# A change to a kernel

A Trainium2 kernel in raw Bass. Each change is traced through the code before it is run; then its result is given, and at the end why.

## The inputs

From the reference program:

~~~python
D_MODEL = 1024
BATCH = 1
SEQ = 2048
DEPTH = 1
CTX_LEN = 256
GRID_W = 64
CONV_WIDTH = 512
HGRN_WIDTH = 512
MIX_WIDTH = CONV_WIDTH + HGRN_WIDTH
HGRN_HEAD_DIM = 128
HGRN_HEADS = HGRN_WIDTH // HGRN_HEAD_DIM
CONV_K = 31
CONV_PAD = (CONV_K - 1) // 2
CHUNK = 64
N_EXPERTS = 16
EXPERT_FF = D_MODEL
CAPACITY_FACTOR = 2
N_MOD = 6
EPS = 1e-6
OFF_CONV_A = 0
OFF_CONV_B = OFF_CONV_A + CONV_WIDTH
OFF_Q = OFF_CONV_B + CONV_WIDTH
OFF_I = OFF_Q + HGRN_WIDTH
OFF_FF = OFF_I + HGRN_WIDTH
OFF_FB = OFF_FF + HGRN_WIDTH
OFF_G = OFF_FB + HGRN_WIDTH
IN_COLS = OFF_G + HGRN_WIDTH
kernel_name = 'hymba_conformer_hgrn2_ecmoe_dit'
_drawn_inputs = setup_inputs
def setup_inputs(seed: int = 0) -> dict:
    key = jax.random.key(seed)
    ks = jax.random.split(key, 21)
    f32 = jnp.float32
    def nrm(k, shape, scale):
        return jax.random.normal(k, shape, f32) * scale
    return {
        'x': nrm(ks[0], (BATCH, SEQ, D_MODEL), 1.0),
        'c': nrm(ks[1], (BATCH, D_MODEL), 1.0),
        'ctx': nrm(ks[2], (BATCH, CTX_LEN, D_MODEL), 1.0),
        'c_ctx': nrm(ks[3], (D_MODEL,), 1.0),
        'ada_w': nrm(ks[4], (DEPTH, D_MODEL, N_MOD * D_MODEL), D_MODEL ** -0.5),
        'ada_b': nrm(ks[5], (DEPTH, N_MOD * D_MODEL), 0.02),
        'norm1_g': 1.0 + nrm(ks[6], (DEPTH, D_MODEL), 0.02),
        'w_in': nrm(ks[7], (DEPTH, D_MODEL, IN_COLS), D_MODEL ** -0.5),
        'conv_taps': nrm(ks[8], (DEPTH, CONV_K, CONV_WIDTH), CONV_K ** -0.5),
        'conv_bias': nrm(ks[9], (DEPTH, CONV_WIDTH), 0.02),
        'conv_ln_g': 1.0 + nrm(ks[10], (DEPTH, CONV_WIDTH), 0.02),
        'conv_ln_b': nrm(ks[11], (DEPTH, CONV_WIDTH), 0.02),
        'hgrn_lb_logits': nrm(ks[12], (DEPTH + 1, 2, HGRN_WIDTH), 0.5),
        'hgrn_norm_g': 1.0 + nrm(ks[13], (DEPTH, HGRN_WIDTH), 0.02),
        'w_out': nrm(ks[14], (DEPTH, MIX_WIDTH, D_MODEL), MIX_WIDTH ** -0.5),
        'norm2_g': 1.0 + nrm(ks[15], (DEPTH, D_MODEL), 0.02),
        'router_w': nrm(ks[16], (DEPTH, D_MODEL, N_EXPERTS), D_MODEL ** -0.5),
        'w_gate': nrm(ks[17], (DEPTH, N_EXPERTS, D_MODEL, EXPERT_FF), D_MODEL ** -0.5),
        'w_up': nrm(ks[18], (DEPTH, N_EXPERTS, D_MODEL, EXPERT_FF), D_MODEL ** -0.5),
        'w_down': nrm(ks[19], (DEPTH, N_EXPERTS, EXPERT_FF, D_MODEL), EXPERT_FF ** -0.5),
        'final_g': 1.0 + nrm(ks[20], (D_MODEL,), 0.02),
    }
def setup_inputs(seed=0):
    import zlib
    import numpy as np
    out = dict(_drawn_inputs(seed))
    spreads = {}
    factors = {'ctx': 6.908,
     'c_ctx': 5.569,
     'norm1_g': 2.703,
     'conv_bias': 16.882,
     'conv_ln_g': 34.736,
     'conv_ln_b': 38.463,
     'hgrn_norm_g': 13.742,
     'final_g': 8.747,
     'norm2_g': 8.0}
    for name, (base, spread) in spreads.items():
        noise = np.random.default_rng([zlib.crc32(name.encode()), seed]).standard_normal(out[name].shape)
        drawn = base * np.exp(spread * noise) if base else spread * noise
        out[name] = __import__('jax').numpy.asarray(drawn.astype(out[name].dtype))
    for name, factor in factors.items():
        out[name] = (out[name] * factor).astype(out[name].dtype)
    return out
~~~

## The kernel

This version passes the check below. Parts that the changes do not touch are left out, as marked.

~~~python
from contextlib import ExitStack
import concourse.bass as bass
from concourse import mybir
F32 = mybir.dt.float32
BF16 = mybir.dt.bfloat16
I32 = mybir.dt.int32
U32 = mybir.dt.uint32
ACT = mybir.ActivationFunctionType
ALU = mybir.AluOpType
AX = mybir.AxisListType
P = 128
D = 1024
# ... lines 13 to 565 left out
def heads_stage(nc, K, I, scr):
# ... lines 567 to 605 left out
    with nc.cleanup_on_exit(), ExitStack() as ctx:
# ... lines 607 to 677 left out
        def there(i, prev, cur, nxt):
            return prev if i < 0 else cur if i < NU else nxt
        def due(h, i, after, prev, cur):
            if cur and 0 <= i - after < NSEG:
                return [(h, i - after)]
            if prev and 0 <= i + NU - after < NSEG:
                return [(h - 1, i + NU - after)]
            return []
        with nc.Block() as block:
            @block.sync
            def _(sp):
# ... lines 689 to 722 left out
                def one(h, prev, cur, nxt):
                    if nxt:
                        load_w(h + 1)
                    if prev:
# ... lines 727 to 736 left out
            def _(pool):
# ... lines 738 to 792 left out
                def one(h, prev, cur, nxt):
                    for i in steps(cur):
                        if there(i + 1, prev, cur, nxt):
                            decay_k(h, i + 1)
                        for r, j in due(h, i, 10, prev, cur):
                            normed(r, j)
                        if there(i + 2, prev, cur, nxt):
                            keep(h, i + 2)
                        for r, j in due(h, i, 12, prev, cur):
                            low(r, j)
                heads(pool, one)
            @block.scalar
            def _(act):
                wait(act, lb_ok, 1)
                nc.scalar.activation(lbd[:], lbd[:], ACT.Tanh, scale=0.5).then_inc(lb_ok, 1)
                def split(h, d):
                    wait(act, w_in[d], h * 16 + 16)
                    wait(act, pj_ps, U(h, d - 1))
                    nc.scalar.activation(whi[:, d], wst[:, d], ACT.Copy).then_inc(w_hi, 1)
                def gate(h, i):
                    h, i = at(h, i)
                    p, n = i % 2, size(i)
                    wait(act, pj_ps, U(h, i) + 1)
                    wait(act, kk_ok, U(h, i - 1))
                    wait(act, lf_ok, U(h, i - 1))
                    nc.scalar.activation(G[:, p, 0:n], pj[:, 0:n], ACT.Tanh, scale=0.5).then_inc(th_ok, 1)
                def logs(h, i):
                    h, i = at(h, i)
                    p, n = i % 2, size(i)
                    wait(act, f_ok, U(h, i) + 1)
                    wait(act, at_ps, X(h, i - 1))
                    wait(act, qi_ok, X(h, i - 1))
                    nc.scalar.activation(E[:, p, 0:n], G[:, p, 0:n], ACT.Ln).then_inc(lf_ok, 1)
                def exps(h, i):
                    h, i = at(h, i)
                    p, n, nt = i % 2, size(i), tiles(i)
                    real = UNITS[i][1] >= 0
                    wait(act, d_ok, U(h, i) + 1)
                    if real:
                        nc.scalar.activation(E[:, p, 0:n], B[:, p, 0:n], ACT.Exp).then_inc(ee_ok, 1)
                        wait(act, ee_ok, X(h, i) + 1)
                    nc.scalar.activation(B[:, p, 0:n], B[:, p, 0:n], ACT.Exp, scale=-1.0).then_inc(eb_ok, 1)
                    wait(act, s_ok, U(h, i) + 1)
                    wait(act, kd_ok, U(h, i - 1))
                    wait(act, kx_ok, X(h, i - 1) * 3)
                    wait(act, qi_ok, X(h, i - 1))
                    wait(act, ch_ok, C(h, i - 1))
                    w = SMW if real else 9
                    nc.scalar.activation(se[:, p, 0:nt, 0:w], sm[:, p, 0:nt, 0:w], ACT.Exp).then_inc(es_ok, 1)
                def turn(h, i):
                    h, i = at(h, i)
                    p, n = i % 2, size(i)
                    wait(act, kt_ps, U(h, i) + 1)
                    wait(act, u_ps, U(h, i - 1))
                    nc.scalar.activation(KT[:, p, 0:n], pk[:, 0:n], ACT.Copy).then_inc(kt_ok, 1)
                def squares(r, j):
                    wait(act, o_ok, r * NX + AFTER - 1 + j)
                    if j >= 2:
                        wait(act, ms_ps, r * NSEG + j - 1)
                    nc.scalar.activation(sqb[:, j % 2], of[:, j], ACT.Square).then_inc(osq_ok, 1)
                def mean_log(r, j):
                    wait(act, ms_ps, r * NSEG + j + 1)
                    if j >= 2:
                        wait(act, y_ok, r * NSEG + j - 1)
                    nc.scalar.activation(rsb[:, j % 2], pm[:], ACT.Ln, bias=K["eps"][:, 0:1]).then_inc(ln_ok, 1)
                def inverse_root(r, j):
                    wait(act, ln_ok, r * NSEG + j + 1)
                    nc.scalar.activation(rsb[:, j % 2], rsb[:, j % 2], ACT.Exp, scale=-0.5).then_inc(rs_ok, 1)
                def half_tanh(r, j):
                    wait(act, g_in, r * 16 + 16)
                    if j >= 2:
                        wait(act, hm_ok, r * NSEG + j - 1)
                    nc.scalar.activation(tg[:, j % 2], gT[:, seg(j)], ACT.Tanh, scale=0.5).then_inc(tg_ok, 1)
                def cast(r, j):
                    wait(act, hm_ok, r * NSEG + j + 1)
                    wait(act, m_out[j % 2], r * 64 + 32 * (j // 2) + 16)
                    nc.scalar.activation(mh[:, j % 2], of[:, j], ACT.Copy).then_inc(hmh_ok, 1)
                split(0, 0)
                split(0, 1)
                gate(0, 0)
                logs(0, 0)
                gate(0, 1)
# ... lines 875 to 903 stand in the diff
                wait(dve, hpar_in, 48)
                wait(dve, m_out[0], 16)
                wait(dve, m_out[1], 16)
                nc.vector.tensor_tensor(lbd[:], lbr[:, 0], lbr[:, 1], ALU.subtract).then_inc(lb_ok, 1)
                wait(dve, lb_ok, 2)
                nc.vector.tensor_scalar(gh[:], lbd[:], -0.25, 0.25, ALU.mult, ALU.add).then_inc(lb_ok, 1)
                nc.vector.tensor_scalar(gb[:], lbd[:], 0.25, 0.75, ALU.mult, ALU.add).then_inc(lb_ok, 1)
                nc.vector.tensor_scalar(ng[:], ng[:], 0.5, None, ALU.mult).then_inc(lb_ok, 1)
                wait(dve, lb_ok, 5)
                wait(dve, msk_ok, 5)
                def split(h, d):
                    wait(dve, w_hi, h * 2 + d + 1)
                    nc.vector.tensor_tensor(wlo[:, d], wst[:, d], whi[:, d], ALU.subtract).then_inc(w_lo, 1)
                def constants(h, d):
                    nc.vector.tensor_copy(lh[:, d, 0:1], gh[:, d, bass.ds(h, 1)]).then_inc(hd_ok, 1)
                    nc.vector.tensor_copy(lh[:, d, 1:2], gb[:, d, bass.ds(h, 1)]).then_inc(hd_ok, 1)
                def forget(h, i):
                    h, i = at(h, i)
                    p, n, d = i % 2, size(i), UNITS[i][0]
                    wait(dve, th_ok, U(h, i) + 1)
                    if i < 2:
                        wait(dve, hd_ok, h * 4 + 2 * i + 2)
                    nc.vector.tensor_scalar(G[:, p, 0:n], G[:, p, 0:n], lh[:, d, 0:1], lh[:, d, 1:2], ALU.mult,
                                            ALU.add).then_inc(f_ok, 1)
                def sums(h, i):
                    h, i = at(h, i)
                    p, n, nt, d = i % 2, size(i), tiles(i), UNITS[i][0]
                    mid, end = (CH // 2 - 1, P - 1) if d == 0 else (CH // 2, 0)
                    wait(dve, lf_ok, U(h, i) + 1)
                    wait(dve, kh_ok, U(h, i - 1))
                    way = slice(0, n) if d == 0 else slice(n - 1, None, -1)
                    nc.vector.tensor_tensor_scan(B[:, p, way], segm[:, 0:n], E[:, p, way], 0.0, ALU.mult, ALU.add)\
                        .then_inc(b_ok, 1)
                    b4 = B[:, p, 0:n].rearrange("p (t b j) -> p t b j", b=BLK, j=CH)
                    b3 = B[:, p, 0:n].rearrange("p (t j) -> p t j", j=P)
                    s3 = sm[:, p, 0:nt]
                    wait(dve, b_ok, 3 * U(h, i) + 1)
                    wait(dve, es_ok, U(h, i - 1))
                    nc.vector.tensor_copy(s3[:, :, 0:4], b4[:, :, :, mid]).then_inc(b_ok, 1)
                    nc.vector.tensor_copy(s3[:, :, 8:9], b3[:, :, end:end + 1]).then_inc(b_ok, 1)
                    wait(dve, b_ok, 3 * U(h, i) + 3)
                    nc.vector.tensor_tensor(b4, b4, s3[:, :, 0:4].unsqueeze(3).broadcast_to([P, nt, BLK, CH]),
                                            ALU.subtract).then_inc(d_ok, 1)
                    ins = nc.vector.tensor_tensor(s3[:, :, 4:8], s3[:, :, 8:9].broadcast_to([P, nt, BLK]), s3[:, :, 0:4],
                                                  ALU.subtract)
                    if UNITS[i][1] >= 0:
                        for to, j0, count, c in cross(d):
                            ins = nc.vector.tensor_tensor(s3[:, :, c:c + count],
                                                          s3[:, :, to:to + 1].broadcast_to([P, nt, count]),
                                                          s3[:, :, j0:j0 + count], ALU.subtract)
                    ins.then_inc(s_ok, 1)
                def decay_q(h, i):
                    h, i = at(h, i)
                    s = UNITS[i][1]
                    if s < 0:
                        return
                    wait(dve, ee_ok, X(h, i) + 1)
                    wait(dve, q_in[s], h * 16 + 16)
                    nc.vector.tensor_tensor(E[:, i % 2], qT[:, s * SEG:(s + 1) * SEG], E[:, i % 2], ALU.mult)\
                        .then_inc(qh_ok, 1)
                def decay_q_start(h, i):
                    h, i = at(h, i)
                    p = i % 2
                    if UNITS[i][1] < 0:
                        return
                    wait(dve, qh_ok, X(h, i) + 1)
                    wait(dve, es_ok, U(h, i) + 1)
                    wait(dve, o_ps, X(h, i - 1))
                    b4 = lambda t: t[:, p].rearrange("p (t b j) -> p t b j", b=BLK, j=CH)
                    nc.vector.tensor_tensor(b4(QI), b4(E), se[:, p, :, 0:4].unsqueeze(3).broadcast_to([P, ST, BLK, CH]),
                                            ALU.mult).then_inc(qi_ok, 1)
                def mask(h, i):
                    h, i = at(h, i)
                    if UNITS[i][1] < 0:
                        return
                    if isinstance(h, int) and h == 0 and i == 2:
                        wait(dve, zero_ok, 3)
                    wait(dve, at_ps, X(h, i) + 1)
                    wait(dve, o_ps, X(h, i - 1))
                    nc.vector.memset(flag[:], 0.0)
                    nc.vector.copy_predicated(AT[:, i % 2], msk[:, UNITS[i][0]].bitcast(U32), pat[:]).then_inc(at_ok, 1)
                def chain(h, i):
                    p, d = i % 2, UNITS[i][0]
                    done = C(h, i) + 1
                    wait(dve, o_ps, X(h, i - 1))
                    wait(dve, ch_ok, C(h, i))
                    if UNITS[i][1] < 0:
                        nc.vector.memset(S[:, d, 0, :], 0.0).then_inc(ch_ok, 1)
                    else:
                        nc.vector.tensor_copy(S[:, d, 0, :], S[:, d, tiles(i - 2), :]).then_inc(ch_ok, 1)
                    wait(dve, u_ps, U(h, i) + 1)
                    wait(dve, es_ok, U(h, i) + 1)
                    for n, t in enumerate(order(i)):
                        wait(dve, ch_ok, done + n)
                        nc.vector.scalar_tensor_tensor(S[:, d, n + 1, :], S[:, d, n, :], se[:, p, t, 8:9],
                                                       pu[p][:, t * P:(t + 1) * P], ALU.mult, ALU.add).then_inc(ch_ok, 1)
                def collect(h, i):
                    h, i = at(h, i)
                    s = UNITS[i][1]
                    if s < 0:
                        return
                    sl = oT[:, s * SEG:(s + 1) * SEG]
                    wait(dve, o_ps, X(h, i) + 1)
                    if first[i]:
                        nc.vector.tensor_copy(sl, po[i % 2][:]).then_inc(o_ok, 1)
                    else:
                        j = READ.index(s)
                        wait(dve, o_ok, X(h, i))
                        if j == 0:
                            wait(dve, hml_ok, h * NSEG)
                        nc.vector.tensor_tensor(of[:, j], sl, po[i % 2][:], ALU.add).then_inc(o_ok, 1)
                def gated(r, j):
                    wait(dve, tg_ok, r * NSEG + j + 1)
                    nc.vector.scalar_tensor_tensor(tg[:, j % 2], tg[:, j % 2], 1.0, gT[:, seg(j)], ALU.add, ALU.mult)\
                        .then_inc(sg_ok, 1)
                def read(r, j):
                    if j == 0:
                        nc.vector.tensor_copy(ngh[:], ng[:, bass.ds(r, 1)]).then_inc(ng_ok, 1)
                    n = r * NSEG + j + 1
                    wait(dve, y_ok, n)
                    wait(dve, sg_ok, n)
                    wait(dve, ng_ok, r + 1)
                    nc.vector.scalar_tensor_tensor(of[:, j], of[:, j], ngh[:, 0:1], tg[:, j % 2], ALU.mult, ALU.mult)\
                        .then_inc(hm_ok, 1)
                for d in range(2):
                    constants(0, d)
                    split(0, d)
# ... lines 1031 to 1050 stand in the diff
                            read(r, j)
                        if nxt and i in (6, 7):
                            split(h + 1, i - 6)
                        if nxt and i in (7, 8):
                            constants(h + 1, i - 7)
                heads(dve, one)
            @block.tensor
            def _(pe):
                def project(h, i, mm):
                    h, i = at(h, i)
                    d, n, t0 = UNITS[i][0], size(i), tok0(i)
                    k = mm // 3
                    if mm == 0:
                        wait(pe, w_lo, h * 2 + d + 1)
                        wait(pe, th_ok, U(h, i))
                    w = (whi, whi, wlo)[mm % 3][:, d, k, :]
                    x = K[("hhi", "hlo", "hhi")[mm % 3]][:, k, t0:t0 + n]
                    ins = nc.tensor.matmul(pj[:, 0:n], w, x, start=(mm == 0), stop=(mm == 3 * KD - 1))
                    if mm == 3 * KD - 1:
                        ins.then_inc(pj_ps, 1)
                def transposes(h, i):
                    h, i = at(h, i)
                    p = i % 2
                    wait(pe, kd_ok, U(h, i) + 1)
                    wait(pe, kt_ok, U(h, i))
                    for t in range(tiles(i)):
                        last = nc.tensor.transpose(pk[:, t * P:(t + 1) * P], KK[:, p, t * P:(t + 1) * P], K["ident"][:])
                    last.then_inc(kt_ps, 1)
                def score(h, i, n):
                    h, i = at(h, i)
                    p = i % 2
                    if UNITS[i][1] < 0:
                        return
                    if n == 0:
                        wait(pe, qh_ok, X(h, i) + 1)
                        wait(pe, kx_ok, X(h, i) * 3 + 3)
                        wait(pe, at_ok, X(h, i))
                    ins = nc.tensor.matmul(pat[:, n * CH:(n + 1) * CH], KX[:, p, n * P:(n + 1) * P],
                                           E[:, p, n * CH:(n + 1) * CH], start=True, stop=True)
                    if n == ST * BLK - 1:
                        ins.then_inc(at_ps, 1)
                def update(h, i, t):
                    p, v0 = i % 2, tok0(i) // P
                    if t >= tiles(i):
                        return
                    if t == 0:
                        wait(pe, kt_ok, U(h, i) + 1)
                        wait(pe, ch_ok, C(h, i - 1))
                        if UNITS[i][1] < 0:
                            wait(pe, vc_in, h * 16 + 16)
                        else:
                            wait(pe, v_in[UNITS[i][1]], h * 16 + 16)
                    ins = nc.tensor.matmul(pu[p][:, t * P:(t + 1) * P], KT[:, p, t * P:(t + 1) * P], v[:, v0 + t, :],
                                           start=True, stop=True)
                    if t == tiles(i) - 1:
                        ins.then_inc(u_ps, 1)
                def output(h, i, mm):
                    h, i = at(h, i)
                    p, d, v0 = i % 2, UNITS[i][0], tok0(i) // P
                    if UNITS[i][1] < 0:
                        return
                    if mm == 0:
                        wait(pe, at_ok, X(h, i) + 1)
                        wait(pe, qi_ok, X(h, i) + 1)
                        wait(pe, o_ok, X(h, i - 1))
                        wait(pe, ch_ok, C(h, i + 1))
                    if mm < ST:
                        nc.tensor.matmul(po[p][:, mm * P:(mm + 1) * P], v[:, v0 + mm, :], AT[:, p, mm * P:(mm + 1) * P],
                                         start=(mm == 0), stop=False, skip_group_check=True)
                    else:
                        n = mm - ST
                        t = order(i)[n]
                        ins = nc.tensor.matmul(po[p][:, t * P:(t + 1) * P], S[:, d, n, :], QI[:, p, t * P:(t + 1) * P],
                                               start=False, stop=(n == ST - 1), skip_group_check=True)
                        if n == ST - 1:
                            ins.then_inc(o_ps, 1)
                def mean(r, j):
                    wait(pe, osq_ok, r * NSEG + j + 1)
                    wait(pe, ln_ok, r * NSEG + j)
                    nc.tensor.matmul(pm[:], K["mean_p"][:], sqb[:, j % 2], start=True, stop=True).then_inc(ms_ps, 1)
                for i in range(3):
                    for mm in range(3 * KD):
                        project(0, i, mm)
                transposes(0, 0)
                def one(h, prev, cur, nxt):
# ... lines 1136 to 1148 stand in the diff
                        if near:
                            transposes(h, i + 1)
                        for n in range(ST * BLK):
                            if ahead and n < 12:
                                project(h, i + 3, 12 + n)
                            if near:
                                score(h, i + 1, n)
                heads(pe, one)
def outproj_stage(nc, K, I, scr):
    with nc.cleanup_on_exit(), ExitStack() as ctx:
        m = Mem(nc, ctx)
        wst = m.sb("owst", [P, 2, KD, SEG])
        whi = m.sb("owhi", [P, KD, D], BF16)
        wlo = m.sb("owlo", [P, KD, D], BF16)
        rw = m.sb("rw", [P, KD, NE])
        mrow = m.sb("mrow", [P, 3, D])
        xt = m.sb("xt", [P, 2, D])
        mx = m.sb("mx", [P, 2, 2, KD, P], BF16)
        t1 = m.sb("t1", [P, 2, D])
        x1 = m.sb("x1", [P, 2, D])
        junk = m.sb("ojunk", [P, D])
        st = m.sb("st", [P, 2, 4])
        h2 = m.sb("h2", [P, 2, D])
        row32 = m.sb("row", [P, 2, ROWW], I32)
        row = row32[:].bitcast(BF16)
        prob = row32[:, :, D:ROWW].bitcast(F32)
        h2T = m.sb("h2T", [P, D])
        nm = m.sb("nm", [P, 2, 4])
        pe_ = m.sb("pexp", [P, 2, NE])
        pT = m.sb("pT", [NE, T])
        pout = [m.ps(f"pout{i}", [P, 2, SEG]) for i in range(2)]
        ptp = m.ps("ptp", [P, 2, SEG])
        plg = m.ps("plg", [P, SEG])[:, 0:NE]
        ppt = m.ps("ppt", [P, SEG])[0:NE, 0:P]
        w_in, w_hi, w_lo, r_in = m.sems("ow_in", 4), m.sem("ow_hi"), m.sem("ow_lo"), m.sem("or_in")
        x_in, m_in = m.sems("ox_in", 2), m.sems("om_in", 2)
        out_ps, t1_ok, x1_ok, ss_ok, sd_ok, rs_ok, hn_ok, h2_ok = (
            m.sems("oo_ps", 2), m.sems("ot1", 2), m.sems("ox1", 2), m.sems("oss", 2), m.sems("osd", 2),
            m.sems("ors", 2), m.sems("ohn", 2), m.sems("oh2", 2))
        hi_ok, lo_ok, tp_ps, tp_ok, lg_ps, mx_ok, ex_ok, ri_ok, pr_ok, pt_ps, pt_ok = (
            m.sems("ohi", 2), m.sems("olo", 2), m.sems("otp", 2), m.sems("otc", 2), m.sems("olg", 2), m.sems("omx", 2),
            m.sems("oex", 2), m.sems("ori", 2), m.sems("opr", 2), m.sems("oppt", 2), m.sems("optc", 2))
        x1_out, row_out = m.sems("x1_out", 2), m.sems("orow_out", 2)
        pT_out = m.sem("pT_out")
        wv = I["w_out"][0].rearrange("(k p) n -> p k n", p=P)
        def piece(w):
            return w // 2, slice(w % 2 * KD // 2, (w % 2 + 1) * KD // 2)
        def steps(engine, step):
            def two(i):
                step(i * 2 + 2, 0, i + 1, (True, True, True))
                step(i * 2 + 3, 1, i + 1, (True, True, True))
            step(0, 0, 0, (True, False, False))
            step(1, 1, 0, (True, True, False))
            peeled(engine, NT // 2 - 1, two)
            step(NT, 0, NT // 2, (False, True, True))
            step(NT + 1, 1, NT // 2, (False, False, True))
        def tile_rows(ap, t):
            return ap[bass.ds(t * P, P), :]
        with nc.Block() as block:
            @block.sync
            def _(sp):
                def load_mixed(t, p, n):
                    wait(sp, out_ps[p], n)
                    sp.dma_start(mx[:, p], scr["mixed"][bass.ds(t, 1), :, :, :, :].rearrange("t p a c j -> (t p) a c j"))\
                        .then_inc(m_in[p], 16)
                for w in range(4):
                    c, ks = piece(w)
                    sp.dma_start(wst[:, c, ks], wv[:, ks, c * SEG:(c + 1) * SEG]).then_inc(w_in[w], 16)
                    if w == 1:
                        for t in range(2):
                            load_mixed(t, t, 0)
                sp.dma_start(rw[:], I["router_w"][0].rearrange("(k p) e -> p k e", p=P)).then_inc(r_in, 16)
                for j, r in enumerate((0, 2, 1)):
                    sp.dma_start(mrow[:, j], scr["modrows"][2 * r:2 * r + 2, :].rearrange("a n -> (a n)")
                                 .partition_broadcast(P)).then_inc(r_in, 16)
                def load_x(t, p, n):
                    wait(sp, x1_ok[p], n)
                    sp.dma_start(xt[:, p], tile_rows(I["x"][0], t)).then_inc(x_in[p], 16)
                def store_x1(t, p, n):
                    wait(sp, x1_ok[p], n + 1)
# ... lines 1229 to 1346 left out
            def _(pe):
                def project(p, n, c):
                    if isinstance(n, int) and n == 0:
                        wait(pe, w_lo, 2 * c + 2)
                    if c == 0:
                        wait(pe, m_in[p], n * 16 + 16)
                        wait(pe, t1_ok[p], n)
                    last = triple(nc, pout[p][:, c, :], [
                        (mx[:, p, 0, k, :], mx[:, p, 1, k, :], whi[:, k, c * SEG:(c + 1) * SEG],
                         wlo[:, k, c * SEG:(c + 1) * SEG]) for k in range(KD)])
                    if c == 1:
                        last.then_inc(out_ps[p], 1)
# ... lines 1359 to 1378 left out
                def step(t, p, n, have):
                    if have[0]:
                        project(p, n, 0)
                    if have[2]:
                        logits(p, n - 1)
                    if have[0]:
                        project(p, n, 1)
# ... lines 1386 to 1424 left out
        before = m.sb("before", [P, P])
# ... lines 1426 to 1553 left out
def moe_stage(nc, K, I, scr, EW, out):
    NB, NS, HALVES, HEAD_START = EW.NB, EW.NS, EW.HALVES, EW.HEAD_START
    wst, whi, wlo, w_in, w_hi, w_lo = EW.st, EW.hi, EW.lo, EW.loaded, EW.hi_ok, EW.lo_ok
    with nc.cleanup_on_exit(), ExitStack() as ctx:
# ... lines 1558 to 1575 left out
        gate = m.sb("gate", [P, 2])
# ... lines 1577 to 1609 left out
        with nc.Block() as block:
# ... lines 1611 to 1755 left out
            def _(dve):
# ... lines 1757 to 1798 left out
                def weigh(e, s, c):
# ... lines 1800 to 1804 left out
                    nc.vector.scalar_tensor_tensor(ysb[:, s, c * SEG:(c + 1) * SEG], pd[q % 2][:], gate[:, s:s + 1],
# ... lines 1806 to 1833 left out
                def body(e, nxt):
                    wait(dve, got, e * 32 + 32)
                    wait(dve, y_ok, e * 4)
                    nc.vector.tensor_scalar(gate[:], probs[:, :, bass.ds(e + D, 1)]
# ... lines 1838 to 1931 left out
def build(nc, I, out, debug=False):
# ... lines 1933 to 1943 left out
    with ExitStack() as whole:
# ... lines 1945 to 1958 left out
        with ExitStack() as mixer:
            mm = Mem(nc, mixer)
            K["hhi"] = mm.sb("hhi", [P, KD, TC + T], BF16)
            K["hlo"] = mm.sb("hlo", [P, KD, TC + T], BF16)
# ... lines 1963 to 1990 left out
~~~

## The check

Each version is built for the chip and then run in the instruction-level simulator with its race detector on. The run must end, and the outputs must be finite and agree with the reference within bounds. A version can fail by a data race, a semaphore race, a deadlock, NaN or inf, wrong values, a read of memory that it has not written, or a refusal by the build. The simulator fills memory that was never written with NaN and refuses most reads of bytes that still belong to an earlier tile. The race detector takes semaphore waits and drains, with what follows from them, as order. Queue order serves between TensorE's matmuls and transposes, except in the row-tile case below; on another engine it does not order a compute instruction's write after an earlier compute instruction's read, whatever the distance. It also counts as data races, when nothing orders them, two engines on one PSUM bank and 32-partition quadrant, reads included; two matmuls from different row tiles of one tiling mode into one bank and quadrant; and two Pool instructions in which different Q7 cores both read or both write the same 16 partitions, the cores being counted from each operand's start partition. A wait on an engine's compute instruction covers its earlier compute instructions. Most reads of SBUF or PSUM bytes last written under another tensor's name are refused, padding included.

## Change 1, to the kernel above

~~~diff
--- before.py
+++ after.py
@@ -875,29 +875,30 @@
                 exps(0, 0)
                 logs(0, 1)
                 turn(0, 0)
+                exps(0, 1)
                 gate(0, 2)
                 def one(h, prev, cur, nxt):
                     for i in steps(cur):
                         for r, j in due(h, i, 9, prev, cur):
                             squares(r, j)
-                        if there(i + 1, prev, cur, nxt):
-                            exps(h, i + 1)
-                        for r, j in due(h, i, 10, prev, cur):
-                            inverse_root(r, j)
                         if there(i + 2, prev, cur, nxt):
                             logs(h, i + 2)
                         for r, j in due(h, i, 9, prev, cur):
                             mean_log(r, j)
                         if there(i + 1, prev, cur, nxt):
                             turn(h, i + 1)
-                        if there(i + 3, prev, cur, nxt):
-                            gate(h, i + 3)
+                        if there(i + 2, prev, cur, nxt):
+                            exps(h, i + 2)
                         for r, j in due(h, i, 10, prev, cur):
-                            half_tanh(r, j)
+                            inverse_root(r, j)
                         for r, j in due(h, i, 11, prev, cur):
                             cast(r, j)
                         if nxt and i in (6, 7):
                             split(h + 1, i - 6)
+                        for r, j in due(h, i, 10, prev, cur):
+                            half_tanh(r, j)
+                        if there(i + 3, prev, cur, nxt):
+                            gate(h, i + 3)
                 heads(act, one)
             @block.vector
             def _(dve):
@@ -1031,20 +1032,23 @@
                 forget(0, 0)
                 sums(0, 0)
                 forget(0, 1)
+                sums(0, 1)
                 def one(h, prev, cur, nxt):
                     for i in steps(cur):
+                        if cur:
+                            mask(h, i)
                         if there(i + 1, prev, cur, nxt):
-                            sums(h, i + 1)
+                            decay_q(h, i + 1)
                         if there(i + 2, prev, cur, nxt):
                             forget(h, i + 2)
-                        if cur:
-                            mask(h, i)
-                            chain(h, i)
-                        if there(i + 1, prev, cur, nxt):
-                            decay_q(h, i + 1)
-                            decay_q_start(h, i + 1)
                         if i - 2 < (NU if cur else 0) and there(i - 2, prev, cur, nxt):
                             collect(h, i - 2)
+                        if cur:
+                            chain(h, i)
+                        if there(i + 2, prev, cur, nxt):
+                            sums(h, i + 2)
+                        if there(i + 1, prev, cur, nxt):
+                            decay_q_start(h, i + 1)
                         for r, j in due(h, i, 10, prev, cur):
                             gated(r, j)
                         for r, j in due(h, i, 11, prev, cur):
@@ -1136,13 +1140,13 @@
                     for i in steps(cur):
                         ahead = there(i + 3, prev, cur, nxt)
                         for mm in range(12):
-                            if ahead:
-                                project(h, i + 3, mm)
                             if mm < ST:
                                 if cur:
                                     update(h, i, mm)
                             elif i - 1 < (NU if cur else 0) and there(i - 1, prev, cur, nxt):
                                 output(h, i - 1, mm - ST)
+                            if ahead:
+                                project(h, i + 3, mm)
                         for r, j in due(h, i, 9, prev, cur):
                             mean(r, j)
                         near = there(i + 1, prev, cur, nxt)
~~~

### Trace

1. The diff, in order.
- ACT prologue: adds `exps(0, 1)` (E, B, se; `ee_ok`, `eb_ok`, `es_ok`).
- ACT loop: `exps` goes from unit i+1 to i+2, after `turn`. `inverse_root` moves after it. `half_tanh` and `gate` move behind `cast` and `split` (`tg_ok`, `th_ok`, `hmh_ok`, `w_hi`).
- DVE prologue: adds `sums(0, 1)` (B, sm).
- DVE loop: order becomes `mask(i)`, `decay_q(i+1)`, `forget(i+2)`, `collect(i-2)`, `chain(i)`, `sums(i+2)`, `decay_q_start(i+1)`, then the unchanged `gated` and `read`.
- PE loop: `update`/`output` go ahead of `project(h, i + 3, mm)` (pu, po, pj).
No new buffer or shape appears.

2. Does the earlier `sums(i+2)` overwrite live B or sm? Take i=2, so unit 4 in slot 0, previously unit 2. `wait(dve, kh_ok, U(h, i - 1))` with unit 4 asks for U(3), all units through 2. `wait(dve, es_ok, U(h, i - 1))` likewise asks for `exps(2)` before sm is written. `exps(2)` on ACT ran in trip 0. The printed counts follow the unit, so they stay right. The Pool body that raises `kh_ok` is left out.

3. Does `exps(i+2)` overwrite se[p] while `chain(i)` reads it? For unit 4 it has `wait(act, ch_ok, C(h, i - 1))`, that is C(3), which includes the chain of unit 2, issued in DVE trip 2 before `sums(4)`. `kd_ok` U(3) and `qi_ok` X(3) cover units through 2. For E[0], `logs(4)` waits `at_ps` X(3) and `qi_ok` X(3), so `score(2)` and `decay_q_start(2)` are finished. Protected.

4. Does the main cycle of units advance? In trip i, `logs(i+2)` needs `forget(i+2)`, which DVE issues before `chain(i)`. `chain(i)` needs `u_ps` from `update(i)`, which needs `turn(i)` from ACT trip i-1. `sums(i+2)` needs `logs(i+2)`. `exps(i+2)` needs `sums(i+2)`. `turn(i+1)` needs `transposes(i+1)`, whose decay needs `exps(i+1)`, one trip back. `project(i+3, 0)` needs `th_ok` U(i+3), raised by `gate(i+2)` a trip earlier. `output(i-1)` needs `mask(i-1)` and `chain(i-1)`, also a trip earlier. No loop here.

5. Does `constants(h+1, d)` overwrite lh while `forget` reads it on the same engine? The VectorE queue alone is no order for that write. In trip 7 the `sums(9)` before it waits `lf_ok` for unit 9, and `logs(9)` waited `f_ok` for unit 9. That wait covers the forgets through unit 9, so both constants calls are ordered.

6. Now the tail work, where ACT and DVE feed each other. `due` with `after` 10 gives segment j+1 in the same trip in which `after` 11 gives segment j. With a unit count of NU, the first such trip of head 0 has 10 → (0,1) and 11 → (0,0), whichever head the trip is written under.

7. ACT in that trip now runs `cast(0,0)` and only afterwards `half_tanh(0,1)`. `cast(0,0)` has `wait(act, hm_ok, r * NSEG + j + 1)`, so `hm_ok` ≥ 1. The increment is in `read(0,0)`: `nc.vector.scalar_tensor_tensor(of[:, j], ...).then_inc(hm_ok, 1)`.

8. Is `read(0,0)` reachable on DVE? The loop runs `gated(r, j)` for `due(..., 10, ...)` first, then `read(r, j)` for `due(..., 11, ...)`. `gated(0,1)` has `wait(dve, tg_ok, r * NSEG + j + 1)`, so `tg_ok` ≥ 2. The preceding trip ran only `half_tanh(0,0)`, giving `tg_ok` = 1. The second increment comes from `half_tanh(0,1)`, queued on ACT behind `cast(0,0)`.

9. Could another increment break the loop? `tg_ok` is raised only in `half_tanh`, and `hm_ok` only in `read`, in the printed lines of their engines. Could `read(0,0)` have been issued a trip earlier? Its `due` is 11, so no. ACT waits for `hm_ok` = 1 while it is 0; DVE waits for `tg_ok` = 2 while it is 1. The Trainium skill's architecture overview says that each engine has its own instruction stream and synchronizes through semaphores; its PSUM page calls the ScalarE and VectorE queues strict FIFO. Neither later instruction can pass the blocked wait. The old order put `half_tanh` before `cast`, so this cycle was absent.

10. Remaining places. `inverse_root` after `exps(i+2)` delays Pool's `normed`, but `decay_k(i+1)` precedes `normed`, so `turn` and `exps` still get what they need. `split(h+1, 0)` in trip 6 waits for projections through unit 8, issued in PE trip 5. The PE swap leaves each bank's waits at its `mm == 0` or `t == 0` call.

11. The printed waits keep the moved accesses to B, sm, se, E and lh ordered up to the stall. The cycle `cast(0,0)` → `read(0,0)` → `gated(0,1)` → `half_tanh(0,1)` → `cast(0,0)` exists on every schedule, at the second trip of head 0's tail. The forecast is a deadlock.

Verdict before the run: it deadlocks (chance of passing: 3 in 100).

### Result

The version deadlocked.

~~~text
DeadlockException: Deadlock detected!
simulate(): machine quiescent with 42 timeline(s) still parked — deadlock:
  core 0 I-13574: parked on SemWait { wait: SyncWait { sync_type: semaphore, id: 155, ant_name: Some("hml_ok"), wait_mode: sem_ge_reg, wait_value: None, wait_reg: Some("SP_tmp_4217") }, receive_overhead_ns: 0 }
  core 0 I-13601: parked on SemWait { wait: SyncWait { sync_type: semaphore, id: 153, ant_name: Some("hm_ok"), wait_mode: sem_ge_reg, wait_value: None, wait_reg: Some("Activation_tmp_5240") }, receive_overhead_ns: 4 }
  core 0 I-4614: parked on SemWait { wait: SyncWait { sync_type: semaphore, id: 149, ant_name: Some("hrs_ok"), wait_mode: sem_ge_reg, wait_value: None, wait_reg: Some("Pool_tmp_4611") }, receive_overhead_ns: 35 }
  core 0 I-6389: parked on SemWait { wait: SyncWait { sync_type: semaphore, id: 151, ant_name: Some("tg_ok"), wait_mode: sem_ge_reg, wait_value: None, wait_reg: Some("DVE_tmp_6386") }, receive_overhead_ns: 7 }
  core 0 I-8211: parked on SemWait { wait: SyncWait { sync_type: semaphore, id: 123, ant_name: Some("hth_ok"), wait_mode: sem_ge_reg, wait_value: None, wait_reg: Some("PE_tmp_8208") }, receive_overhead_ns: 29 }
[cut]
~~~

## Trying a fix

Steps 6 to 9 found it: Activation parks on `hm_ok` (id 153) in `cast`, DVE on `tg_ok` (id 151) in `gated`. The other parked waits likely follow; the message is cut. Repair: issue `half_tanh` before `cast`, as the change's own reordering broke only that.

~~~diff
--- before.py
+++ after.py
@@ -892,10 +892,10 @@
                         for r, j in due(h, i, 10, prev, cur):
                             inverse_root(r, j)
+                        for r, j in due(h, i, 10, prev, cur):
+                            half_tanh(r, j)
                         for r, j in due(h, i, 11, prev, cur):
                             cast(r, j)
                         if nxt and i in (6, 7):
                             split(h + 1, i - 6)
-                        for r, j in due(h, i, 10, prev, cur):
-                            half_tanh(r, j)
                         if there(i + 3, prev, cur, nxt):
                             gate(h, i + 3)
~~~

`half_tanh(0,1)` now raises `tg_ok` to 2 before ACT waits in `cast(0,0)`, so `gated(0,1)` and then `read(0,0)` can run. For j >= 2 `half_tanh` needs only `read(j - 2)`, issued a trip earlier. No buffer, count or semaphore changes. The remaining risk is a race that the stall hid in the moved `exps` and `sums`, or a wait in left-out Pool and SP lines; the printed counts follow units, so passing is likely. Chance of passing: 88 in 100.

The patched version passed the check.

The run confirms that the stall is gone and that no fault behind it failed the check; the patched version was not run on a chip. The patch cures the fault. It gives up the place of `half_tanh` behind `cast` and `split`. "needs only `read(j - 2)`" is false: `half_tanh` also has `wait(act, g_in, r * 16 + 16)`. That the other parked waits follow was a guess, partly at left-out Pool and SP lines.

## Why change 1 failed

The deciding rule comes from the code's waits plus the skill pages' in-order engine streams: an increment queued behind a blocked wait cannot come to its aid. The kernel before the change had the same DVE order, `gated` before `read`, but ACT ran `half_tanh` before `cast`, which protected it. A chip would hang too, by those rules; not run.

The trace in hindsight. The forecast of a deadlock was right. Steps 7 and 8 decided it, and step 9 closed the cycle by engine order. Step 11 is false in "at the second trip of head 0's tail": the tail starts with `squares` at 9, and `cast(0, 0)` is due at 11, the third trip; it is the second only counted from `half_tanh`. Steps 5 and 10 use unit 9 and unit 8, which rest on a unit count of 10 that is not printed. Step 2 rests on the left-out Pool body, as it says; steps 3, 4 and 10 rest on it too, for `kd_ok`, for the decay before `transposes` and for what `normed` delays, without saying so. Step 1 lists E and `ee_ok` for `exps(0, 1)`, but `exps` touches them only for a real unit. `chain` takes a real unit's start state from unit i - 2, so unit 1 has to be a context unit; `UNITS` is not printed. The patched version settles, for the checker, the doubts on B, sm, se, E and lh, since it keeps those moves. The trace named no second fault, and the run showed none.

To carry over. When calls are reordered on an in-order engine, look at each increment that now stands behind a wait, whichever of the two calls moved. Follow, with the unit and segment numbers of each call, what that wait needs on the other engines, queue order included. If the chain comes back to the increment, the kernel deadlocks.
